# A change to a kernel

A Trainium2 kernel in raw Bass. Each change is traced through the code before it is run; then its result is given, and at the end why.

## The inputs

From the reference program:

~~~python
D_MODEL = 1024
BATCH = 1
SEQ = 512
DEPTH = 1
DN_HEADS = 8
DN_HEAD_DIM = 128
DN_WIDTH = DN_HEADS * DN_HEAD_DIM
CONV_K = 5
CHUNK = 64
MLA_HEADS = 8
Q_LORA = 512
KV_LORA = 256
NOPE_DIM = 128
ROPE_DIM = 64
V_DIM = 128
QK_DIM = NOPE_DIM + ROPE_DIM
MLA_WIDTH = MLA_HEADS * V_DIM
ROPE_THETA = 10000.0
Q_BLOCK = 128
N_EXPERTS = 16
CAPACITY_FACTOR = 2
D_EXPERT = 1024
N_BRANCHES = 2
N_MOD = 6
EPS = 1e-6
IN_SPLITS = (3 * DN_WIDTH,
             DN_WIDTH,
             2 * DN_HEADS,
             2 * DN_HEADS,
             Q_LORA,
             KV_LORA,
             ROPE_DIM,
             N_BRANCHES * D_MODEL)
N_IN = sum(IN_SPLITS)
DEPTH_2 = 2
MIX_WIDTH = D_MODEL
CONV_A_WIDTH = MIX_WIDTH // 4
DIFF_WIDTH = MIX_WIDTH // 2
CONF_WIDTH = MIX_WIDTH - CONV_A_WIDTH - DIFF_WIDTH
N_DIFF_HEADS = 4
DIFF_HEAD_DIM = DIFF_WIDTH // (2 * N_DIFF_HEADS)
DIFF_V_DIM = 2 * DIFF_HEAD_DIM
SHORT_CONV_K = 3
CONF_CONV_K = 31
RMS_EPS = 1e-6
LN_EPS = 1e-5
def setup_inputs(seed=0):
    out = dict(first_inputs(seed))
    for name, value in second_inputs(seed + 1).items():
        if name != "x":
            out[name + "_2"] = value
    return out
def setup_inputs(seed=0):
    import zlib
    import numpy as np
    out = dict(_drawn_inputs(seed))
    spreads = {}
    factors = {'g_mix': 3.314,
     'dn_o_gain': 3.682,
     'q_gain': 8.0,
     'kv_gain': 4.433,
     'g_ffn': 3.352,
     'glu_b_2': 6.726,
     'conf_dw_b_2': 3.529,
     'conf_ln_g_2': 6.58,
     'conf_ln_b_2': 7.772,
     'lam_k1_2': 4.737,
     'lam_k2_2': 8.0,
     'diff_subln_g_2': 4.528,
     'ffn_norm_g_2': 3.172,
     'final_norm_g_2': 2.824}
    for name, (base, spread) in spreads.items():
        noise = np.random.default_rng([zlib.crc32(name.encode()), seed]).standard_normal(out[name].shape)
        drawn = base * np.exp(spread * noise) if base else spread * noise
        out[name] = __import__('jax').numpy.asarray(drawn.astype(out[name].dtype))
    for name, factor in factors.items():
        out[name] = (out[name] * factor).astype(out[name].dtype)
    return out
~~~

## The kernel

This version passes the check below. Parts that the changes do not touch are left out, as marked.

~~~python
from contextlib import ExitStack
import numpy as np
import concourse.bass as bass
from concourse import mybir
F32 = mybir.dt.float32
I32 = mybir.dt.int32
F32R = mybir.dt.float32r
ALU = mybir.AluOpType
ACT = mybir.ActivationFunctionType
AX_X = mybir.AxisListType.X
P = 128
SEQ, DM = 512, 1024
TT = SEQ // P
KD = DM // P
EPS, LN_EPS = 1e-6, 1e-5
HEADS, HD = 8, 128
CONV_K = 5
NOPE, ROPE, VD = 128, 64, 128
QK = NOPE + ROPE
Q_LORA, KV_LORA = 512, 256
EXPERTS, CAP = 16, 64
PAIRS = EXPERTS // 2
LAYERS = 2
FB = 2816 // P
CONF_K = 31
MAGIC = 12582912.0
TWO_PI_HI = 6.28125
TWO_PI_MID = float(np.float32(2 * np.pi - 6.28125))
TWO_PI_LO = float(2 * np.pi - 6.28125 - np.float32(2 * np.pi - 6.28125))
PI_IN = 3.1415925
RING = 8
RAW = 4
N_MOD1 = 0
N_LATENT = N_MOD1 + 8
N_MERGE = N_LATENT + 3
N_OUT = N_MERGE + 16
N_EXPERT = N_OUT + 4
PER_PAIR, PER_LAYER = 24, 48
N_LAYER = N_EXPERT + PAIRS * PER_PAIR
M_IN, M_OUT, M_UP = 0, 11, 15
M_DOWN = M_UP + FB
C_B, C_CQ, C_CKV, C_KR, C_GATES = 4096, 4128, 4640, 4896, 4960
R_C, R_BMOD, R_GMIX, R_GFFN, R_QG, R_KVG, R_OG, R_A = 0, 8, 56, 64, 72, 76, 78, 79
L_MIX, L_FFN, L_GLU, L_DWB, L_LNG, L_LNB, L_SC, L_SUB, L_DW, L_ROWS = 0, 8, 16, 20, 22, 24, 26, 32, 33, 95
def build(nc, A, out):
    ctx = ExitStack()
    sems = {}
    def sem(name):
        if name not in sems:
            sems[name] = ctx.enter_context(nc.semaphore(name))
        return sems[name]
    with ctx:
        base = nc.sbuf_base + (-nc.sbuf_base) % 64
        top = nc.sbuf_usable_end
        def at(name, offset, shape, dt=F32):
            return nc.alloc_sbuf_tensor_at(name, shape, dt, offset=base + offset)
        class Region:
            def __init__(self, start, end):
                self.pos, self.end = start, end
            def __call__(self, name, shape, dt=F32):
                t = at(name, self.pos, shape, dt)
                self.pos += 4 * int(np.prod(shape[1:]))
                self.pos += (-self.pos) % 32
                assert self.pos <= self.end, (name, self.pos, self.end)
                return t
# ... lines 66 to 68 left out
        HT_AT = everything.pos
        hT = everything("hT", [P, KD, SEQ])
        XN_AT = everything.pos
        xn = everything("xn", [P, TT, DM])
        XN_END = everything.pos
# ... lines 74 to 84 left out
        gt2_b = everything("gt2_b", [P, DM])
        o_tok = at("o_tok", GT2_AT, [P, TT, P])
        q_sq = at("q_sq", GT2_AT + 2048, [P, SEQ])
        ROUTER_AT = everything.pos
        w_router = everything("w_router", [P, KD, EXPERTS])
        SMALL_AT = everything.pos
# ... lines 91 to 97 left out
        ARENA, ARENA_END = everything.pos, everything.end
        bank = [ctx.enter_context(nc.psum_tensor(f"bank{i}", [P, 512], F32)) for i in range(8)]
# ... lines 100 to 106 left out
        HEADW_AT = r.pos
# ... lines 108 to 158 left out
        level_blk = sr("level_blk", [P, 7, P])
        assert sr.pos <= HEADW_AT + 16384 + 6144 + 4096 + 4096 + 2048
        gt1_b = at("gt1_b", ARENA_END - 4096, [P, DM])
        r = Region(HEADW_AT, ARENA_END - 4096)
        mla_wq = r("mla_wq", [P, 4, 2 * QK])
        mla_wkv = r("mla_wkv", [P, 2, 512])
        oT_mla = r("oT_mla", [P, HEADS, SEQ])
        MERGE_AT = r.pos
# ... lines 167 to 178 left out
        psums = r("psums", [P, 2])
        pinv = r("pinv", [P, 2])
        pT = at("pT", XN_AT, [P, 2, TT, SEQ])
        cqn = at("cqn", XN_AT, [P, TT, 512])
        ckvn = at("ckvn", XN_AT + 8192, [P, TT, 256])
        r = Region(MERGE_AT, ARENA_END - 4096)
        mT = r("mT", [P, KD, SEQ])
        sig = r("sig", [P, 2, 2, SEQ])
        part = r("part", [P, 2, 2, SEQ])
        upd = r("upd", [P, 256])
        r = Region(ARENA, ARENA_END - 8192)
        onehot = r("onehot", [P, TT, 9 * P])
        YE_AT = r.pos
        ye = r("ye", [P, PAIRS, DM])
        xeT = r("xeT", [P, KD, P])
        hid = r("hid", [P, DM])
        hidT = r("hidT", [P, KD, P])
        slot_tok = r("slot_tok", [P, TT, EXPERTS])
        iota64 = r("iota64", [P, 64])
        iota_p = r("iota_p", [P, 1])
        scat = at("scat", HT_AT, [P, PAIRS, SEQ])
        upd2 = r("upd2", [P, 512])
        r = Region(YE_AT, ARENA_END - 8192)
        aff = r("aff", [P, TT, EXPERTS])
        amax = r("amax", [P, TT])
        asum = r("asum", [P, TT])
        affT = r("affT", [EXPERTS, SEQ])
        work = r("work", [EXPERTS, 2, SEQ])
        zeros16 = r("zeros16", [EXPERTS, SEQ])
        slotT = r("slotT", [EXPERTS, SEQ])
        top8 = r("top8", [EXPERTS, 8, 8])
        pair_sel = r("pair_sel", [EXPERTS, PAIRS, P])
        gate_b = r("gate_b", [P, 2, SEQ])
        r = Region(ARENA, ARENA_END - 8192)
        ffn_hT = r("ffn_hT", [P, FB, SEQ])
        ffn_sg = r("ffn_sg", [P, 4, SEQ])
        gfin_b = at("gfin_b", ARENA_END - 8192, [P, DM])
        gfin2_b = at("gfin2_b", ARENA_END - 4096, [P, DM])
        rows_l = r("rows_l", [L_ROWS, P])
        lam_in = r("lam_in", [P, 4, 64])
# ... lines 219 to 227 left out
        AFTER_FFN = r.pos
        squares = at("squares", HT_AT, [P, TT, DM])
        hT_hi = at("hT_hi", HT_AT, [P, KD, SEQ], F32R)
        yT_hi = at("yT_hi", XN_AT, [P, KD, SEQ], F32R)
# ... lines 232 to 235 left out
        for i in range(2):
            slot = (N_LAYER + RAW + 2 * i) % RING
            w_hi.append(at(f"w_hi{i}", slot * 8192, [P, 2048], F32R))
            w_lo.append(at(f"w_lo{i}", (slot + 1) * 8192, [P, 2048], F32R))
        r = Region(ARENA, ARENA + 4 * FB * SEQ)
        glu = r("glu", [P, 2, 30 + SEQ])
        conf = r("conf", [P, 2, SEQ])
# ... lines 243 to 255 left out
        PARTS_AT = r.pos
# ... lines 257 to 267 left out
        ONCE = {
# ... lines 269 to 286 left out
        def reached(eng, name):
            eng.wait_ge(step[name], step_count[name])
        EACH_TURN = {
# ... lines 290 to 319 left out
        def in_turn(eng, name, turn):
            per_turn, place = turn_place[name]
            eng.wait_ge(once_a_turn[name], turn * per_turn + place)
        block = ctx.enter_context(nc.Block())
        def arrived(eng, n, it=0, per=0):
            eng.wait_ge(landed[n % RING], it * (16 * per // RING) + 16 * (n // RING + 1))
        def parts_ready(eng, m, l):
            eng.wait_ge(lo_ready, l * PER_LAYER + RAW + m + 1)
        def parts_free(eng, m, l):
            eng.wait_ge(parts_used, l * PER_LAYER + m + 1)
        def split_k(w, m):
            return w[m % 2][:, :].rearrange("p (k n) -> p k n", k=KD)
        def split_wide(w, m):
            return w[m % 2][:, :].rearrange("p (k n) -> p k n", k=2)
        def kview(n):
            return ring[n % RING][:, :].rearrange("p (k n) -> p k n", k=KD)
        def wide(n):
            return ring[n % RING][:, :].rearrange("p (k n) -> p k n", k=2)
        def kcols(w, c0, n):
            return w[:, c0:c0 + n].rearrange("(k p) n -> p k n", p=P)
# ... lines 340 to 342 left out
        def _(sp):
            def load(n, dst, src, it=0, per=0, slots=1):
                if slots and (n >= RING or per):
                    sp.wait_ge(chunk_used, it * per + (n - RING + slots))
                sp.dma_start(dst, src).then_inc(landed[n % RING], 16)
            def load_head(h, parts, landed_in):
                for s in parts:
                    src = heads_w[:, :, s, bass.ds(h, 1), :] if not isinstance(h, int) else heads_w[:, :, s, h:h + 1, :]
                    sp.dma_start(head_w[:, :, s * HD:(s + 1) * HD].unsqueeze(2), src).then_inc(landed_in, 16)
            def load_qkv(h):
                load_head(h, range(3), sem("qkv_w_in"))
            def load_z(h):
                load_head(h, range(3, 4), sem("z_w_in"))
            def load_mla(i):
                c = bass.ds(i * (2 * QK), 2 * QK) if not isinstance(i, int) else slice(0, 2 * QK)
                sp.dma_start(mla_wq[:], A["w_uq"][0][:, c].rearrange("(k p) n -> p k n", p=P)).then_inc(sem("mla_w_in"), 16)
                c = bass.ds(i * 512, 512) if not isinstance(i, int) else slice(0, 512)
                sp.dma_start(mla_wkv[:], A["w_ukv"][0][:, c].rearrange("(k p) n -> p k n", p=P)).then_inc(sem("mla_w_in"), 16)
# ... lines 361 to 366 left out
            def load_mod2(h):
                src = w_mod[:, 2048:].rearrange("(k p) (h n) -> p k h n", p=P, h=HEADS)
                src = src[:, :, bass.ds(h, 1), :] if not isinstance(h, int) else src[:, :, h:h + 1, :]
                sp.dma_start(mod2_w[:].unsqueeze(2), src).then_inc(sem("mod2_w_in"), 16)
            sp.wait_ge(chunk_used, N_LATENT)
            load_mod2(0)
# ... lines 373 to 386 left out
            load_mla(0)
            sp.dma_start(gt1_b[:], A["b_mod"][0:1, 2048:3072].to_broadcast([P, DM])).then_inc(sem("gate_b_in"), 16)
            sp.dma_start(gt2_b[:], A["b_mod"][0:1, 5120:6144].to_broadcast([P, DM])).then_inc(sem("gate_b_in"), 16)
            with sp.Fori(1, HEADS // 2) as i:
                in_turn(sp, "mla_w_used", i - 1)
# ... lines 392 to 403 left out
            with sp.Fori(0, PAIRS) as pair:
                n = N_EXPERT
                for w in (A["w_gate"][0], A["w_up"][0], A["w_down"][0]):
                    for j in range(4):
                        for a in range(2):
                            src = w[bass.ds(pair * 2 + a, 1), j * 256:(j + 1) * 256, :].rearrange("e (k p) n -> p (e k) n", p=P)
                            load(n, wide(n), src, pair, PER_PAIR)
                            n += 1
            def load_raw(m, src, l, chunks=1):
                if chunks:
                    sp.wait_ge(lo_ready, l * PER_LAYER + m + chunks)
                dst = raw[m % RAW][:, :].rearrange("p (k n) -> p k n", k=2 if m >= M_DOWN else KD)
                sp.dma_start(dst, src).then_inc(raw_landed[m % RAW], 16)
            for l in range(LAYERS):
                m = M_IN
# ... lines 419 to 441 left out
        def _(pool):
# ... lines 443 to 478 left out
            with pool.Fori(0, HEADS) as h:
                pool.wait_ge(sem("head_done"), 1)
                in_turn(pool, "head_q_ready", h)
                def scaled(dst, src, qty, d):
                    col = head_q[:, qty, :].rearrange("p (t d) -> p t d", d=2)[:, :, d:d + 1].to_broadcast([P, TT, P])
                    return pool.tensor_tensor(dst[:, d], src[:], col, ALU.mult)
                def level(lv):
                    mask = level_mask[:, lv:lv + 1, :].to_broadcast([P, TT, P])
                    pool.tensor_tensor(solve_S[:, lv % 2], l_neg[:], mask, ALU.mult).then_inc(sem("S_ready"), 1)
# ... lines 488 to 508 left out
            pool.wait_ge(sem("x_ready"), 1)
            pool.memset(onehot[:, :, PAIRS * P:], 0.0)
            pool.iota(iota64[:], pattern=[[1, 64]], base=0, channel_multiplier=0, allow_small_or_imprecise_dtypes=True)
            for a in range(2):
                pool.drain()
                pool.iota(iota_p[a * 64:a * 64 + 64, :], pattern=[[0, 1]], base=0, channel_multiplier=1,
                          allow_small_or_imprecise_dtypes=True)
            pool.drain()
            pool.memset(pair_sel[:], 0.0)
            pool.memset(zeros16[:], 0.0)
            pool.drain()
            sel = pair_sel[:].rearrange("k r (a n) -> k r a n", a=2)
            pool.affine_select(out=sel, in_=sel, pattern=[[-2, PAIRS], [-1, 2], [0, 64]], compare_op=ALU.not_equal,
                               fill=1.0, base=0, channel_multiplier=1)
            pool.drain().then_inc(step["route_consts"], 1)
            pool.wait_ge(chunk_used, N_LAYER - RING + RAW)
            pool.sem_inc(lo_ready, RAW)
            pool.wait_ge(sem("x_ready"), 2)
            pool.memset(causal[:], 0.0)
            pool.memset(ones[:], 1.0)
            pool.drain()
            pool.affine_select(out=causal[:], in_=causal[:], pattern=[[-1, P]], compare_op=ALU.is_ge, fill=-1e30,
                               base=0, channel_multiplier=1)
            pool.drain().then_inc(step["block2_consts"], 1)
            with pool.Fori(0, LAYERS) as l:
                for m in range(PER_LAYER):
                    pool.wait_ge(hi_ready, l * PER_LAYER + m + 1)
                    pool.tensor_tensor(w_lo[m % 2][:], raw[m % RAW][:], w_hi[m % 2][:].bitcast(F32), ALU.subtract).then_inc(lo_ready, 1)
                    if m == M_OUT + 1:
                        in_turn(pool, "o2_rstd", l)
                        for hd in range(3):
                            o = o2_pairs[hd // 2][:, hd % 2]
                            r4 = rstd[:, hd * TT:(hd + 1) * TT].unsqueeze(2).to_broadcast([P, TT, P])
                            pool.tensor_tensor(o, o, r4, ALU.mult).then_inc(sem("o2_scaled"), 1)
        @block.scalar
        def _(act):
            def copy(dst, src):
                return act.activation(dst, src, ACT.Copy)
            def flat(ap):
                return ap.rearrange("(r p) -> r p", p=P)
            def row_rms(scratch, t):
                act.activation(scratch[:, t, :], x[:, t, :], ACT.Square, accum_out=ss[:, t:t + 1])
                act.drain()
                act.activation(rms[:, t:t + 1], ss[:, t:t + 1], ACT.Sqrt, scale=1.0 / DM, bias=eps_col[:, 0:1]).then_inc(sem("rms_ready"), 1)
            def norm_sums(n):
                for t in range(TT):
                    if isinstance(n, int) and n == 0:
                        act.wait_ge(sem("x_in"), 16 * TT)
                        row_rms(xn, t)
                    else:
                        act.wait_ge(sem("x_tile"), (n - 1) * TT + t + 1)
                        row_rms(squares, t)
            rows = ((R_C, A["c"][0]), (R_BMOD, A["b_mod"][0]), (R_GMIX, A["g_mix"][0]), (R_GFFN, A["g_ffn"][0]),
# ... lines 562 to 587 left out
            def norm_turned(n, gain, shift):
                for k in range(1, KD, 2):
                    act.wait_ge(sem("turned"), n * KD + k + 1)
                    act.activation(hT[:, k, :], bank[4 + k % 4][:], ACT.Identity, scale=gain(k),
                                   bias=0.0 if shift is None else shift(k)).then_inc(sem("hT_act"), 1)
# ... lines 593 to 610 left out
            def keep_raw(h, s):
                act.wait_ge(sem("qkv_done"), h * 3 + s + 1)
                copy(qkv_raw[:, s, :], bank[0 if s == 1 else 1][:]).then_inc(sem("raw_ready"), 1)
            def convolved(h, s):
                act.wait_ge(sem("conv_done"), h * 3 + s + 1)
                act.activation(conv_out[:, s, :], conv_out[:, s, :], ACT.Silu).then_inc(sem("silu_done"), 1)
            def q_squared():
                act.drain()
                act.activation(q_sq[:], conv_out[:, 0, :], ACT.Square).then_inc(sem("q_sq_ready"), 1)
            def flat_rows(ap):
                return ap.rearrange("p t n -> p (t n)")
# ... lines 622 to 696 left out
            with act.Fori(0, HEADS // 2) as i:
# ... lines 698 to 703 left out
                def evac_probs(n):
                    act.wait_ge(sem("p_turned"), i * 8 + n + 1)
                    dst = pT[:, n // 4, :, (n % 4) * P:(n % 4 + 1) * P]
                    copy(dst, bank[4 + n % 2][:].rearrange("p (k q) -> p k q", k=TT)).then_inc(sem("pT_ready"), 1)
# ... lines 708 to 716 left out
                for a in range(2):
                    act.wait_ge(sem("pv_done"), i * 2 + a + 1)
                    last = copy(oT_mla[:, bass.ds(i * 2 + a, 1), :].rearrange("p a n -> p (a n)"), bank[6 + a][:])
                last.then_inc(sem("mla_free"), 1)
            with act.Fori(0, 2) as half:
                for c in range(2):
                    for j in range(2):
# ... lines 724 to 734 left out
            act.drain().then_inc(step["aff_exp"], 1)
            for g in range(PAIRS):
                act.wait_ge(sem("scat_rows"), g + 1)
                if g >= 2:
                    act.wait_ge(sem("scat_ready"), g - 1)
                copy(gate_b[:, g % 2, :], bank[2 * (g % 2) + 1][:]).then_inc(sem("gate_b_ready"), 1)
            act.dma_start(gfin_b[:], A["g_final"].rearrange("(a n) -> a n", a=1).to_broadcast([P, DM])).then_inc(sem("gfin_in"), 16)
            act.dma_start(gfin2_b[:], A["final_norm_g_2"].rearrange("(a n) -> a n", a=1).to_broadcast([P, DM])).then_inc(sem("gfin_in"), 16)
            def gathered(n):
                act.wait_ge(sem("gather_done"), n)
                for k in range(4, 8):
                    last = act.activation(xeT[:, k, :], bank[5][:, (k - 4) * P:(k - 3) * P], ACT.Identity,
                                          scale=mod_g2[:, k:k + 1], bias=mod_sh2[:, k:k + 1])
                last.then_inc(sem("xeT_act"), 1)
            gathered(1)
            with act.Fori(0, PAIRS) as pair:
                in_turn(act, "gate_done", pair)
                for hf in range(2):
                    act.activation(hid[:, hf * 512:(hf + 1) * 512], bank[hf][:], ACT.Silu).then_inc(sem("silu_hid"), 1)
                gathered(pair + 2)
                act.wait_ge(sem("hid_turned"), pair * 2 + 1)
                copy(hidT[:, 0:4, :].rearrange("p k n -> p (k n)"), bank[0][:]).then_inc(sem("hidT_act"), 1)
                in_turn(act, "down_done", pair)
                copy(ye[:, bass.ds(pair, 1), 0:512].rearrange("p a n -> p (a n)"), bank[6][:]).then_inc(sem("ye_act"), 1)
            for t in range(TT):
                act.wait_ge(sem("x_tile"), TT + t + 1)
                row_rms(xn, t)
            act.sem_inc(sem("rows_l_free"), 1)
            reached(act, "block2_consts")
            copy(ident_r[:], ident[:])
            copy(causal_r[:], causal[:]).then_inc(step["mask_parts"], 1)
            def split(m):
                act.wait_ge(raw_landed[m % RAW], l * (16 * PER_LAYER // RAW) + 16 * (m // RAW + 1))
                parts_free(act, m, l)
                copy(w_hi[m % 2][:], raw[m % RAW][:]).then_inc(hi_ready, 1)
            def turned_hi(n, gain):
                for k in range(KD):
                    act.wait_ge(sem("turned"), (n + 2) * KD + k + 1)
                    act.activation(hT_hi[:, k, :], bank[4 + k % 4][:], ACT.Copy, scale=gain(k)).then_inc(sem("hT_hi_ready"), 1)
            def split_hid(j):
                act.wait_ge(sem("ffn_hid"), l * FB + 2 * j + 2)
                parts_free(act, M_DOWN + j, l)
                copy(ffn_hi[:, j % 2], ffn_hT[:, 2 * j:2 * j + 2, :]).then_inc(sem("ffn_hi_ready"), 1)
            with act.Fori(0, LAYERS) as l:
                split(0)
                split(1)
# ... lines 781 to 784 left out
                for r0, name in rows:
                    n = A[name].shape[1] // P
                    act.dma_start(rows_l[r0:r0 + n, :], A[name][bass.ds(l, 1)].rearrange("l (r p) -> (l r) p", p=P))\
                        .then_inc(sem("rows_l_in"), 16)
                for r0, name in ((L_SC, "short_conv_w_2"), (L_DW, "conf_dw_w_2")):
                    n = A[name].shape[1] * 2
                    act.dma_start(rows_l[r0:r0 + n, :], A[name][bass.ds(l, 1)].rearrange("l j (b p) -> (l j b) p", p=P))\
                        .then_inc(sem("rows_l_in"), 16)
                for j, name in enumerate(("lam_q1_2", "lam_k1_2", "lam_q2_2", "lam_k2_2")):
                    act.dma_start(lam_in[:, j, :], A[name][bass.ds(l, 1)].to_broadcast([P, 64])).then_inc(sem("rows_l_in"), 16)
                norm_sums(l * 2 + 3)
                in_turn(act, "cols_l_ready", l)
# ... lines 797 to 806 left out
                def evac_turned(j):
                    for b in range(4):
                        act.wait_ge(sem("qk2_turned"), l * 8 + j * 4 + b + 1)
                        act.activation((q2T, k2T)[j][:, b, :], bank[(4 if j == 0 else 0) + b][:], ACT.Copy,
                                       scale=0.125 if j == 0 else 1.0).then_inc(sem("qk2T_ready"), 1)
# ... lines 812 to 820 left out
                def exps(n):
                    w = (n % 4 + 1) * P
                    for m in range(2):
                        j = (n % 2) * 2 + m
                        act.wait_ge(sem("nmax2_ready"), l * 32 + 2 * n + m + 1)
                        act.activation(p2[:, j, 0:w], bank[j][:, 0:w], ACT.Exp, bias=nmax2[:, j:j + 1],
                                       accum_out=psum2[:, j:j + 1]).then_inc(sem("exp2_done"), 1)
                def evac_a(n):
                    w = n % 4 + 1
                    act.wait_ge(sem("a_turned"), l * 16 + n + 1)
                    copy(aT[:, n % 2, 0:w, :], bank[4][:, 0:w * P].rearrange("p (k q) -> p k q", k=w))\
                        .then_inc(sem("aT_ready"), 1)
                def evac_o(n):
                    act.wait_ge(sem("pv2_done"), l * 16 + n + 1)
                    src = bank[5 + n % 2][:, 0:P]
                    act.activation(o2_pairs[n // 8][:, n // 4 % 2, n % 4, :], src, ACT.Copy, scale=pinv2[:, n, 0:1])
                    act.activation(rot[n // 8][:, n % 8 // 4, n % 4 * P:(n % 4 + 1) * P], src, ACT.Square, scale=pinv2[:, n, 0:1],
                                   accum_out=ss[:, n:n + 1]).then_inc(sem("o2_ready"), 1)
# ... lines 839 to 896 left out
        def _(pe):
            mm = pe.matmul
            def norm_turn(n, parts=None):
                for k in range(KD):
                    if k == 0:
                        pe.wait_ge(sem("xn_ready"), n + 1)
                    if k >= 4 and parts is not None:
                        pe.wait_ge(sem("hT_lo_ready"), parts * KD + k - 3)
                    elif k >= 4:
                        pe.wait_ge(sem("hT_act" if k % 2 else "hT_dve"), n * 4 + (k - 4) // 2 + 1)
                    for t in range(TT):
                        last = pe.transpose(bank[4 + k % 4][:, t * P:(t + 1) * P], xn[:, t, k * P:(k + 1) * P], ident[:])
                    last.then_inc(sem("turned"), 1)
            def normed(n):
                pe.wait_ge(sem("hT_act"), n * 4 + 4)
                pe.wait_ge(sem("hT_dve"), n * 4 + 4)
# ... lines 913 to 947 left out
            def project(h, s, k0=0, k1=KD):
                first = isinstance(h, int) and h == 0
                if s == 0 and k0 == 0:
                    pe.wait_ge(sem("qkv_w_in"), h * 48 + 48)
                    if not first:
                        pe.wait_ge(sem("head_done"), h)
                if s == 2 and k0 == 0:
                    pe.wait_ge(sem("raw_ready"), h * 3 + 1)
                for k in range(k0, k1):
                    last = mm(bank[0 if s == 1 else 1][:], head_w[:, k, s * HD:(s + 1) * HD], hT[:, k, :], start=k == 0, stop=k == KD - 1)
                if k1 == KD:
                    last.then_inc(sem("qkv_done"), 1)
            def project_z(h):
                pe.wait_ge(sem("z_w_in"), h * 16 + 16)
                for t in range(TT):
                    for k in range(KD):
                        last = mm(bank[2][:, t * P:(t + 1) * P], hT[:, k, t * P:(t + 1) * P], head_w[:, k, 3 * HD:4 * HD],
                                  start=k == 0, stop=k == KD - 1)
                last.then_inc(sem("z_done"), 1)
            tiles = [slice(t * P, (t + 1) * P) for t in range(TT)]
            def head(h, more):
                def to_tokens(s, b):
                    pe.wait_ge(sem("silu_done"), h * 3 + s + 1)
                    for c in tiles:
                        last = pe.transpose(bank[b][:, c], conv_out[:, s, c], ident[:])
                    last.then_inc(sem("tok_done"), 1)
                def fill(s, k0, k1):
                    if more:
                        project(h + 1, s, k0, k1)
# ... lines 977 to 1114 left out
            with pe.Fori(0, HEADS // 2) as i:
# ... lines 1116 to 1144 left out
                def scores(n):
                    a, q = n // 4, n % 4
                    if n >= 4:
                        pe.wait_ge(sem("exp_done"), i * 8 + n - 3)
                    mm(bank[n % 4][:], qT[:, a, q * P:(q + 1) * P], kT[:, a, :], start=True, stop=False)
                    rs = slice(a * 64, a * 64 + 64)
                    mm(bank[n % 4][:], qrT[rs, q * P:(q + 1) * P], krT[rs, :], start=False, stop=True).then_inc(sem("sc_done"), 1)
                def turn(n):
                    pe.wait_ge(sem("p_ready"), i * 8 + n + 1)
                    if n >= 2:
                        pe.wait_ge(sem("pT_ready"), i * 8 + n - 1)
                    for k in range(TT):
                        last = pe.transpose(bank[4 + n % 2][:, k * P:(k + 1) * P], probs[:, n % 2, k * P:(k + 1) * P], ident[:])
                    last.then_inc(sem("p_turned"), 1)
                def values(a):
                    pe.wait_ge(sem("pT_ready"), i * 8 + 4 * a + 4)
                    for k in range(TT):
                        last = mm(bank[6 + a][:], v_mla[:, k, a * VD:(a + 1) * VD], pT[:, a, k, :], start=k == 0, stop=k == TT - 1)
                    last.then_inc(sem("pv_done"), 1)
# ... lines 1164 to 1220 left out
            reached(pe, "route_consts")
            for g in range(PAIRS):
                if g >= 2:
                    pe.wait_ge(sem("scat_ready"), g - 1)
                mm(bank[2 * (g % 2)][:], pair_sel[:, g, :], slotT[:], start=True, stop=True)
                mm(bank[2 * (g % 2) + 1][:], pair_sel[:, g, :], affT[:], start=True, stop=True).then_inc(sem("scat_rows"), 1)
            def gather(pair):
                for k in range(KD):
                    for t in range(TT):
                        sel = onehot[:, t, pair * P:(pair + 1) * P] if isinstance(pair, int) else onehot[:, t, bass.ds(pair * P, P)]
                        last = mm(bank[4 + k // 4][:, k % 4 * P:(k % 4 + 1) * P], xn[:, t, k * P:(k + 1) * P], sel,
                                  start=t == 0, stop=t == TT - 1)
                last.then_inc(sem("gather_done"), 1)
            pe.wait_ge(sem("onehot_ready"), 1)
            gather(0)
            pe.wait_ge(sem("scat_ready"), PAIRS)
            with pe.Fori(0, PAIRS) as pair:
                def chunk_pair(n, first, lhs, banks, j):
                    for a in range(2):
                        arrived(pe, n + a, pair, PER_PAIR)
                    for kk in range(2):
                        for hf in range(2):
                            for a in range(2):
                                last = mm(bank[banks + hf][a * 64:a * 64 + 64, :], lhs[:, 2 * j + kk, a * 64:a * 64 + 64],
                                          wide(n + a)[:, kk, hf * 512:(hf + 1) * 512], start=2 * j + kk == 0, stop=2 * j + kk == 7)
                                if kk == 1 and hf == 1:
                                    last.then_inc(chunk_used, 1)
                n = N_EXPERT
                pe.wait_ge(sem("xeT_act"), pair + 1)
                pe.wait_ge(sem("xeT_dve"), pair + 1)
                for j in range(4):
                    chunk_pair(n + 2 * j, j == 0, xeT, 0, j)
                pe.drain().then_inc(once_a_turn["gate_done"], 1)
                for j in range(4):
                    chunk_pair(n + 8 + 2 * j, j == 0, xeT, 2, j)
                pe.drain().then_inc(once_a_turn["up_done"], 1)
                pe.wait_ge(sem("onehot_ready"), 2)
                gather(pair + 1)
                pe.wait_ge(sem("hid_ready"), pair * 2 + 2)
                for k in range(KD):
                    last = pe.transpose(bank[k // 4][:, k % 4 * P:(k % 4 + 1) * P], hid[:, k * P:(k + 1) * P], ident[:])
                    if k % 4 == 3:
                        last.then_inc(sem("hid_turned"), 1)
                pe.wait_ge(sem("hidT_act"), pair + 1)
                pe.wait_ge(sem("hidT_dve"), pair + 1)
                for j in range(4):
                    chunk_pair(n + 16 + 2 * j, j == 0, hidT, 6, j)
                pe.drain().then_inc(once_a_turn["down_done"], 1)
            pe.wait_ge(sem("ye_act"), PAIRS)
            pe.wait_ge(sem("ye_dve"), PAIRS)
            pe.wait_ge(sem("xeT_act"), PAIRS + 1)
            pe.wait_ge(sem("xeT_dve"), PAIRS + 1)
            for t in range(TT):
                for hf in range(2):
                    for g in range(PAIRS):
                        last = mm(bank[2 * t + hf][:], scat[:, g, t * P:(t + 1) * P], ye[:, g, hf * 512:(hf + 1) * 512],
                                  start=g == 0, stop=g == PAIRS - 1)
                    last.then_inc(sem("scattered"), 1)
            reached(pe, "block2_consts")
            def mm3(dst, a, b, start, stop, before=False):
                first = mm(dst, a[0], b[0], start=start, stop=False)
                if before:
                    first.then_inc(parts_used, 1)
                mm(dst, a[0], b[1], start=False, stop=False)
                return mm(dst, a[1], b[0], start=False, stop=stop)
            def both(ap, *idx):
                return [part[idx] for part in ap]
            h2T, y2T, hidT2 = (hT_hi, hT_lo), (yT_hi, yT_lo), (ffn_hi, ffn_lo)
            every = slice(None)
            def blocks2(dst, m, b, before=False):
                w = [split_k(part, m) for part in (w_hi, w_lo)]
                for k in range(KD):
                    last = mm3(dst, both(w, every, k, slice(b * P, (b + 1) * P)), both(h2T, every, k), k == 0, k == KD - 1,
                               before and k == 0)
                return last
            def tokens2(dst, t, src, m, before=False):
                w = [split_k(part, m) for part in (w_hi, w_lo)]
                for k in range(KD):
                    last = mm3(dst, both(src, every, k, slice(t * P, (t + 1) * P)), both(w, every, k), k == 0, k == KD - 1,
                               before and k == 0)
                return last
            pe.drain()
            pe.sem_inc(parts_used, 2)
            with pe.Fori(0, LAYERS) as l:
                m = M_IN
                pe.wait_ge(sem("x_ready"), l * 2 + 2)
# ... lines 1307 to 1343 left out
                def scores2(i):
                    hd, q = i // 4, i % 4
                    if i >= 2:
                        pe.wait_ge(sem("exp2_done"), l * 32 + 2 * (i - 2) + 2)
                    rs = slice(hd % 2 * 64, hd % 2 * 64 + 64)
                    for m in range(2):
                        b = m * 2 + hd // 2
                        sc = bank[i % 2 * 2 + m]
                        mm(sc[:, 0:(q + 1) * P], q2T[rs, b, q * P:(q + 1) * P], k2T[rs, b, 0:(q + 1) * P],
                           start=True, stop=False, skip_group_check=True)
                        mm(sc[:, q * P:(q + 1) * P], ident_r[:], causal_r[:], start=False, stop=True, skip_group_check=True)\
                            .then_inc(sem("sc2_done"), 1)
# ... lines 1356 to 1368 left out
                def turn2(i):
                    pe.wait_ge(sem("a_ready"), l * 16 + i + 1)
                    if i >= 1:
                        pe.wait_ge(sem("aT_ready"), l * 16 + i)
                    for k in range(i % 4 + 1):
                        last = pe.transpose(bank[4][:, k * P:(k + 1) * P], p2[:, i % 2 * 2, k * P:(k + 1) * P], ident[:])
                        if i == 11 and k == 0:
                            last.then_inc(parts_used, 1)
                    last.then_inc(sem("a_turned"), 1)
                def values2(i):
                    hd, q = i // 4, i % 4
                    pe.wait_ge(sem("aT_ready"), l * 16 + i + 1)
                    if i >= 2:
                        pe.wait_ge(sem("o2_ready"), l * 16 + i - 1)
                    for k in range(q + 1):
                        last = mm(bank[5 + i % 2][:, 0:P], aT[:, i % 2, k, :], v2[:, k, hd * VD:(hd + 1) * VD],
                                  start=k == 0, stop=k == q)
                    last.then_inc(sem("pv2_done"), 1)
# ... lines 1387 to 1475 left out
        def _(dve):
# ... lines 1477 to 1519 left out
            def row_scale(place, t):
                dve.wait_ge(sem("rms_ready"), place * TT + t + 1)
                dve.reciprocal(rstd[:, t:t + 1], rms[:, t:t + 1])
                dve.drain()
            def norm_scale(n, gain, shift):
                place = n if isinstance(n, int) and n < 2 else n + 1
                for t in range(TT):
                    row_scale(place, t)
                    ts(xn[:, t, :], x[:, t, :], rstd[:, t:t + 1], None, ALU.mult)
                dve.drain().then_inc(sem("xn_ready"), 1)
                if gain is None:
                    return
                norm_turned(n, gain, shift)
            def norm_turned(n, gain, shift):
                for k in range(0, KD, 2):
                    dve.wait_ge(sem("turned"), n * KD + k + 1)
                    if shift is None:
                        last = ts(hT[:, k, :], bank[4 + k % 4][:], gain(k), None, ALU.mult)
                    else:
                        last = ts(hT[:, k, :], bank[4 + k % 4][:], gain(k), shift(k), ALU.mult, ALU.add)
                    last.then_inc(sem("hT_dve"), 1)
# ... lines 1541 to 1573 left out
            def conv_columns(h):
                copy(conv_col[:].unsqueeze(3), cols_b[:].rearrange("p (j s h) -> p j s h", j=CONV_K, s=3)[:, :, :, bass.ds(h, 1)])
# ... lines 1576 to 1589 left out
            def head(h, more):
# ... lines 1591 to 1620 left out
                dve.wait_ge(sem("S_ready"), h * 7 + 1)
                tt(solve_Y[:], solve_S[:, 0], ident[:].unsqueeze(1).to_broadcast([P, TT, P]), ALU.add).then_inc(sem("eye_ready"), 1)
                for lv in range(1, 7):
                    mask = half_mask[:, lv - 1:lv, :].to_broadcast([P, TT, P])
# ... lines 1625 to 1732 left out
                def row_max(n):
                    dve.wait_ge(sem("sc_done"), i * 8 + n + 1)
                    dve.tensor_reduce(nmax[:, n % 2:n % 2 + 1], bank[n % 4][:], AX_X, ALU.max)
                    dve.drain()
                    ts(nmax[:, n % 2:n % 2 + 1], nmax[:, n % 2:n % 2 + 1], -float(QK) ** -0.5, None, ALU.mult).then_inc(sem("nmax_ready"), 1)
# ... lines 1738 to 1765 left out
                        dve.sem_inc(sem("x_tile"), 1)
# ... lines 1767 to 1775 left out
            dve.drain()
            tt(aff[:], aff[:], asum[:].unsqueeze(2).to_broadcast([P, TT, EXPERTS]), ALU.mult)
            dve.drain().then_inc(step["aff_ready"], 1)
            reached(dve, "aff_turned")
# ... lines 1780 to 1799 left out
            def one_hot(e0, e1):
                for t in range(TT):
                    n = e1 - e0
                    last = tt(onehot[:, t, e0 * 64:e1 * 64].rearrange("p (e s) -> p e s", e=n),
                              slot_tok[:, t, e0:e1].unsqueeze(2).to_broadcast([P, n, 64]),
                              iota64[:].unsqueeze(1).to_broadcast([P, n, 64]), ALU.is_equal)
                last.then_inc(sem("onehot_ready"), 1)
            one_hot(0, 2)
            for g in range(PAIRS):
                dve.wait_ge(sem("gate_b_ready"), g + 1)
                stt(scat[:, g, :], bank[2 * (g % 2)][:], iota_p[:], gate_b[:, g % 2, :], ALU.is_equal, ALU.mult)\
                    .then_inc(sem("scat_ready"), 1)
            one_hot(2, EXPERTS)
            def gathered(n):
                dve.wait_ge(sem("gather_done"), n)
                for k in range(4):
                    last = ts(xeT[:, k, :], bank[4][:, k * P:(k + 1) * P], mod_g2[:, k:k + 1], mod_sh2[:, k:k + 1], ALU.mult, ALU.add)
                last.then_inc(sem("xeT_dve"), 1)
            gathered(1)
            with dve.Fori(0, PAIRS) as pair:
                in_turn(dve, "up_done", pair)
                for hf in range(2):
                    dve.wait_ge(sem("silu_hid"), pair * 2 + hf + 1)
                    c = slice(hf * 512, hf * 512 + 512)
                    tt(hid[:, c], hid[:, c], bank[2 + hf][:], ALU.mult).then_inc(sem("hid_ready"), 1)
                gathered(pair + 2)
                dve.wait_ge(sem("hid_turned"), pair * 2 + 2)
                copy(hidT[:, 4:8, :].rearrange("p k n -> p (k n)"), bank[1][:]).then_inc(sem("hidT_dve"), 1)
                in_turn(dve, "down_done", pair)
                copy(ye[:, bass.ds(pair, 1), 512:1024].rearrange("p a n -> p (a n)"), bank[7][:]).then_inc(sem("ye_dve"), 1)
            for t in range(TT):
                for hf in range(2):
                    dve.wait_ge(sem("scattered"), 2 * t + hf + 1)
                    c = slice(hf * 512, hf * 512 + 512)
                    tt(upd2[:], bank[2 * t + hf][:], gt2_b[:, c], ALU.mult)
                    dve.drain()
                    tt(x[:, t, c], x[:, t, c], upd2[:], ALU.add)
                    dve.drain()
                dve.drain().then_inc(sem("x_tile"), 1)
            dve.wait_ge(sem("gfin_in"), 32)
            for t in range(TT):
                row_scale(2, t)
                stt(x[:, t, :], x[:, t, :], rstd[:, t:t + 1], gfin_b[:], ALU.mult, ALU.mult)
                dve.drain().then_inc(sem("x_tile"), 1)
            dve.memset(glu[:, :, 0:30], 0.0)
            dve.memset(prod[:, :, 0:2], 0.0)
            dve.drain()
            dve.drain().then_inc(sem("x_ready"), 1)
            for l in range(LAYERS):
                lam_init = 0.8 - 0.6 * float(np.exp(-0.3 * l))
                dve.memset(lam_c[:, l, 0:1], lam_init)
# ... lines 1851 to 1854 left out
            def turned_lo(n, gain):
                for k in range(KD):
                    dve.wait_ge(sem("hT_hi_ready"), n * KD + k + 1)
                    stt(hT_lo[:, k, :], bank[4 + k % 4][:], gain(k), hT_hi[:, k, :].bitcast(F32), ALU.mult, ALU.subtract)\
                        .then_inc(sem("hT_lo_ready"), 1)
            with dve.Fori(0, LAYERS) as l:
                in_turn(dve, "rows_l_turned", l)
                copy(cols_l[:], bank[0][:, 0:L_ROWS])
# ... lines 1863 to 1874 left out
                in_turn(dve, "lam_exp", l)
                copy(lam_s[:, 2:4].unsqueeze(1), lam_c[:, bass.ds(l, 1), :])
                tt(lam_i[:, 0:1], lam_s[:, 1:2], lam_s[:, 0:1], ALU.subtract)
                dve.drain()
# ... lines 1879 to 1885 left out
                def long_conv(first, last_tap):
                    for j in range(first, last_tap):
                        dve.drain()
                        for b in range(2):
                            w = cols_l[:, L_DW + 2 * j + b:L_DW + 2 * j + b + 1]
                            if j == 0:
                                ts(conf[:, b, :], glu[:, b, 0:SEQ], w, cols_l[:, L_DWB + b:L_DWB + b + 1], ALU.mult, ALU.add)
                            else:
                                stt(conf[:, b, :], glu[:, b, j:j + SEQ], w, conf[:, b, :], ALU.mult, ALU.add)
# ... lines 1895 to 1909 left out
                def row_max2(n):
                    w = (n % 4 + 1) * P
                    for m in range(2):
                        j = n % 2 * 2 + m
                        dve.wait_ge(sem("sc2_done"), l * 32 + 2 * n + m + 1)
                        dve.tensor_reduce(nmax2[:, j:j + 1], bank[j][:, 0:w], AX_X, ALU.max, negate=True).then_inc(sem("nmax2_ready"), 1)
                def combine(n):
                    w, j = (n % 4 + 1) * P, n % 2 * 2
                    dve.wait_ge(sem("exp2_done"), l * 32 + 2 * n + 2)
                    dve.reciprocal(pinv2[:, n, :], psum2[:, j:j + 2])
                    dve.drain()
                    stt(mix2[:, n % 2:n % 2 + 1], psum2[:, j:j + 1], lam_i[:, 0:1], pinv2[:, n, 1:2], ALU.mult, ALU.mult)
                    dve.drain()
                    stt(p2[:, j, 0:w], p2[:, j + 1, 0:w], mix2[:, n % 2:n % 2 + 1], p2[:, j, 0:w], ALU.mult, ALU.add).then_inc(sem("a_ready"), 1)
# ... lines 1924 to 1979 left out
                for c in range(4):
                    for t in range(TT):
# ... lines 1982 to 1984 left out
                        if c == 3:
                            dve.drain().then_inc(sem("x_tile"), 1)
                dve.drain().then_inc(sem("x_ready"), 1)
                norm_scale(l * 2 + 3, None, None)
                turned_lo(l * 2 + 1, lambda k: cols_l[:, L_FFN + k:L_FFN + k + 1])
                def hid_lo(j):
                    dve.wait_ge(sem("ffn_hi_ready"), l * (FB // 2) + j + 1)
                    tt(ffn_lo[:, j % 2], ffn_hT[:, 2 * j:2 * j + 2, :], ffn_hi[:, j % 2].bitcast(F32), ALU.subtract)\
                        .then_inc(sem("ffn_lo_ready"), 1)
# ... lines 1994 to 2000 left out
                for t in range(TT):
                    for hf in range(2):
                        c = slice(hf * 512, hf * 512 + 512)
                        tt(x[:, t, c], x[:, t, c], bank[2 * t + hf][:], ALU.add)
                    dve.drain().then_inc(sem("x_tile"), 1)
                dve.drain().then_inc(sem("x_ready"), 1)
            for t in range(TT):
                row_scale(3 + 2 * LAYERS, t)
                stt(x[:, t, :], x[:, t, :], rstd[:, t:t + 1], gfin2_b[:], ALU.mult, ALU.mult).then_inc(sem("y_ready"), 1)
_INS = ['x', 'c', 'positions', 'w_mod', 'b_mod', 'g_mix', 'w_in', 'conv_w', 'a_log', 'dt_bias', 'dn_o_gain', 'q_gain', 'w_uq',
# ... lines 2011 to 2014 left out
def kernel(**inputs):
# ... lines 2016 to 2024 left out
    for name, a in arrays.items():
        args[name] = nc.dram_tensor(f"in_{name}", a.shape, _mybir.dt.from_np(a.dtype), kind="ExternalInput").ap()
    out = nc.dram_tensor("out", (1, SEQ, DM), _mybir.dt.float32, kind="ExternalOutput").ap()
# ... lines 2028 to 2031 left out
~~~

## The check

Each version is built for the chip and then run in the instruction-level simulator with its race detector on. The run must end, and the outputs must be finite and agree with the reference within bounds. A version can fail by a data race, a semaphore race, a deadlock, NaN or inf, wrong values, a read of memory that it has not written, or a refusal by the build. The simulator fills memory that was never written with NaN and refuses most reads of bytes that still belong to an earlier tile.

## Change 1, to the kernel above

~~~diff
--- before.py
+++ after.py
@@ -188,8 +188,8 @@
         upd = r("upd", [P, 256])
         r = Region(ARENA, ARENA_END - 8192)
         onehot = r("onehot", [P, TT, 9 * P])
-        YE_AT = r.pos
-        ye = r("ye", [P, PAIRS, DM])
+        ye = r("ye", [P, DM])
+        scat_now = r("scat_now", [P, SEQ])
         xeT = r("xeT", [P, KD, P])
         hid = r("hid", [P, DM])
         hidT = r("hidT", [P, KD, P])
@@ -197,8 +197,6 @@
         iota64 = r("iota64", [P, 64])
         iota_p = r("iota_p", [P, 1])
         scat = at("scat", HT_AT, [P, PAIRS, SEQ])
-        upd2 = r("upd2", [P, 512])
-        r = Region(YE_AT, ARENA_END - 8192)
         aff = r("aff", [P, TT, EXPERTS])
         amax = r("amax", [P, TT])
         asum = r("asum", [P, TT])
@@ -521,6 +519,9 @@
             pool.affine_select(out=sel, in_=sel, pattern=[[-2, PAIRS], [-1, 2], [0, 64]], compare_op=ALU.not_equal,
                                fill=1.0, base=0, channel_multiplier=1)
             pool.drain().then_inc(step["route_consts"], 1)
+            with pool.Fori(0, PAIRS) as pair:
+                pool.wait_ge(sem("ye_ready"), pair + 1)
+                pool.tensor_copy(scat_now[:].unsqueeze(1), scat[:, bass.ds(pair, 1), :]).then_inc(sem("scat_taken"), 1)
             pool.wait_ge(chunk_used, N_LAYER - RING + RAW)
             pool.sem_inc(lo_ready, RAW)
             pool.wait_ge(sem("x_ready"), 2)
@@ -754,8 +755,6 @@
                 gathered(pair + 2)
                 act.wait_ge(sem("hid_turned"), pair * 2 + 1)
                 copy(hidT[:, 0:4, :].rearrange("p k n -> p (k n)"), bank[0][:]).then_inc(sem("hidT_act"), 1)
-                in_turn(act, "down_done", pair)
-                copy(ye[:, bass.ds(pair, 1), 0:512].rearrange("p a n -> p (a n)"), bank[6][:]).then_inc(sem("ye_act"), 1)
             for t in range(TT):
                 act.wait_ge(sem("x_tile"), TT + t + 1)
                 row_rms(xn, t)
@@ -1234,7 +1233,10 @@
             pe.wait_ge(sem("onehot_ready"), 1)
             gather(0)
             pe.wait_ge(sem("scat_ready"), PAIRS)
-            with pe.Fori(0, PAIRS) as pair:
+            def scatter(piece, dst):
+                t, hf = piece // 2, piece % 2
+                mm(dst, scat_now[:, t * P:(t + 1) * P], ye[:, hf * 512:(hf + 1) * 512], start=True, stop=True)                    .then_inc(sem("scattered"), 1)
+            def expert_pair(pair, behind):
                 def chunk_pair(n, first, lhs, banks, j):
                     for a in range(2):
                         arrived(pe, n + a, pair, PER_PAIR)
@@ -1245,16 +1247,31 @@
                                           wide(n + a)[:, kk, hf * 512:(hf + 1) * 512], start=2 * j + kk == 0, stop=2 * j + kk == 7)
                                 if kk == 1 and hf == 1:
                                     last.then_inc(chunk_used, 1)
+                def scatter_behind(piece):
+                    if behind:
+                        if piece == 0:
+                            pe.wait_ge(sem("scat_taken"), pair)
+                        if piece >= 2:
+                            pe.wait_ge(sem("x_added"), (pair - 1) * 8 + piece - 1)
+                        scatter(piece, bank[4 + piece % 2][:])
                 n = N_EXPERT
                 pe.wait_ge(sem("xeT_act"), pair + 1)
                 pe.wait_ge(sem("xeT_dve"), pair + 1)
                 for j in range(4):
                     chunk_pair(n + 2 * j, j == 0, xeT, 0, j)
+                    if j < 3:
+                        scatter_behind(j)
                 pe.drain().then_inc(once_a_turn["gate_done"], 1)
+                scatter_behind(3)
                 for j in range(4):
                     chunk_pair(n + 8 + 2 * j, j == 0, xeT, 2, j)
+                    if j < 3:
+                        scatter_behind(4 + j)
                 pe.drain().then_inc(once_a_turn["up_done"], 1)
+                scatter_behind(7)
                 pe.wait_ge(sem("onehot_ready"), 2)
+                if behind:
+                    pe.wait_ge(sem("x_added"), pair * 8)
                 gather(pair + 1)
                 pe.wait_ge(sem("hid_ready"), pair * 2 + 2)
                 for k in range(KD):
@@ -1266,16 +1283,14 @@
                 for j in range(4):
                     chunk_pair(n + 16 + 2 * j, j == 0, hidT, 6, j)
                 pe.drain().then_inc(once_a_turn["down_done"], 1)
-            pe.wait_ge(sem("ye_act"), PAIRS)
-            pe.wait_ge(sem("ye_dve"), PAIRS)
-            pe.wait_ge(sem("xeT_act"), PAIRS + 1)
-            pe.wait_ge(sem("xeT_dve"), PAIRS + 1)
-            for t in range(TT):
-                for hf in range(2):
-                    for g in range(PAIRS):
-                        last = mm(bank[2 * t + hf][:], scat[:, g, t * P:(t + 1) * P], ye[:, g, hf * 512:(hf + 1) * 512],
-                                  start=g == 0, stop=g == PAIRS - 1)
-                    last.then_inc(sem("scattered"), 1)
+            expert_pair(0, False)
+            with pe.Fori(1, PAIRS) as pair:
+                expert_pair(pair, True)
+            pe.wait_ge(sem("scat_taken"), PAIRS)
+            for piece in range(8):
+                if piece >= 4:
+                    pe.wait_ge(sem("x_added"), (PAIRS - 1) * 8 + piece - 3)
+                scatter(piece, bank[piece % 4][:])
             reached(pe, "block2_consts")
             def mm3(dst, a, b, start, stop, before=False):
                 first = mm(dst, a[0], b[0], start=start, stop=False)
@@ -1816,7 +1831,14 @@
                     last = ts(xeT[:, k, :], bank[4][:, k * P:(k + 1) * P], mod_g2[:, k:k + 1], mod_sh2[:, k:k + 1], ALU.mult, ALU.add)
                 last.then_inc(sem("xeT_dve"), 1)
             gathered(1)
-            with dve.Fori(0, PAIRS) as pair:
+            def add_scattered(pair, piece, src):
+                t, c = piece // 2, slice(piece % 2 * 512, piece % 2 * 512 + 512)
+                dve.wait_ge(sem("scattered"), pair * 8 + piece + 1)
+                tt(x[:, t, c], x[:, t, c], src, ALU.add).then_inc(sem("x_added"), 1)
+            def expert_pair(pair, behind):
+                if behind:
+                    for piece in range(8):
+                        add_scattered(pair - 1, piece, bank[4 + piece % 2][:])
                 in_turn(dve, "up_done", pair)
                 for hf in range(2):
                     dve.wait_ge(sem("silu_hid"), pair * 2 + hf + 1)
@@ -1826,16 +1848,17 @@
                 dve.wait_ge(sem("hid_turned"), pair * 2 + 2)
                 copy(hidT[:, 4:8, :].rearrange("p k n -> p (k n)"), bank[1][:]).then_inc(sem("hidT_dve"), 1)
                 in_turn(dve, "down_done", pair)
-                copy(ye[:, bass.ds(pair, 1), 512:1024].rearrange("p a n -> p (a n)"), bank[7][:]).then_inc(sem("ye_dve"), 1)
-            for t in range(TT):
                 for hf in range(2):
-                    dve.wait_ge(sem("scattered"), 2 * t + hf + 1)
                     c = slice(hf * 512, hf * 512 + 512)
-                    tt(upd2[:], bank[2 * t + hf][:], gt2_b[:, c], ALU.mult)
-                    dve.drain()
-                    tt(x[:, t, c], x[:, t, c], upd2[:], ALU.add)
-                    dve.drain()
-                dve.drain().then_inc(sem("x_tile"), 1)
+                    tt(ye[:, c], bank[6 + hf][:], gt2_b[:, c], ALU.mult)
+                dve.drain().then_inc(sem("ye_ready"), 1)
+            expert_pair(0, False)
+            with dve.Fori(1, PAIRS) as pair:
+                expert_pair(pair, True)
+            for piece in range(8):
+                add_scattered(PAIRS - 1, piece, bank[piece % 4][:])
+                if piece % 2:
+                    dve.drain().then_inc(sem("x_tile"), 1)
             dve.wait_ge(sem("gfin_in"), 32)
             for t in range(TT):
                 row_scale(2, t)
~~~

### Trace

1. Hunks in order.
 - Layout: `ye` shrinks from `[P, PAIRS, DM]` to `[P, DM]`, `scat_now` `[P, SEQ]` is new, and `upd2` and the second Region at `YE_AT` go; `aff` to `gate_b` now follow `iota_p`.
 - Pool: a loop of 8 waits `ye_ready` and copies one pair of `scat` to `scat_now`, incrementing `scat_taken`.
 - Activation: the `ye` copy from bank 6 goes, with its `down_done` wait and `ye_act`.
 - PE: `scatter` in banks 4 and 5 is put between the chunk matmuls, gated by `scat_taken` and `x_added`; pair 0 is peeled; the final scatter uses banks 0 to 3; four waits go.
 - DVE: `add_scattered` adds into `x` and increments `x_added`; `ye` is both halves of banks 6 and 7 times `gt2_b`; `ye_ready` follows a drain.

2. Space. After `onehot` the old region took 32768 + 3·4096 + 256 + 256 + 32 + 2048 = 47648 bytes. The new one takes 4096 + 2048 + 12288 + 544 = 18976, then `aff` 256, `amax` 32, `asum` 32, `affT` 2048, `work` 4096, `zeros16` 2048, `slotT` 2048, `top8` 256, `pair_sel` 4096, `gate_b` 4096: 19008 more, 37984 in all. It is smaller, so the assert holds.

3. Do the moved buffers land on live bytes? The routing buffers and `ye` used to share bytes and now do not, so that overlay only loosens. `iota64`, `pair_sel` and `zeros16` are written by Pool after `pool.wait_ge(sem("x_ready"), 1)`, and the merge buffers formerly at those addresses fed the `x` which that semaphore announces. `xeT`, `hid` and `hidT` are written only after a gather. The writers of `aff` are in left-out lines, but they work on the normed result of that same `x`.

4. First write before first read. `ye`: `tt(ye[:, c], bank[6 + hf][:], gt2_b[:, c], ALU.mult)` for hf 0 and 1 covers all 1024 columns. `scat_now`: a 512-column copy covers it. `scat` is written by DVE before `gathered(1)`, and Pool reads it only after `ye_ready` at 1, which comes from a later `dve.drain()`. `gt2_b` is now first read at the end of pair 0; its writers are left out, though the old code read it on the same engine with only `scattered` in between, a PE event that could not itself produce `gt2_b`.

5. Operand rules. Pool's `tensor_copy` moves SBUF to SBUF, `[P,1,512]` on both sides, so no PSUM is involved. Each Q7 core handles its own 16 partitions, and the reader is PE through a semaphore, so the lack of order between cores does not bite. Each DVE product or add takes one PSUM input and one SBUF input, within the one-PSUM-input rule in the Trainium skill's PSUM page. The scatter matmul has K = 128, M = 128, N = 512: one full bank.

6. Is `scat_now` or `ye` overwritten while PE reads it? Pair 1: DVE runs `add_scattered(0, piece)` for all eight pieces, the last waiting `scattered` ≥ 0·8 + 7 + 1 = 8. Only then does it write `ye` and raise `ye_ready` to 2, and Pool copies pair 1 on that value. All eight reads of pair 0's `scat_now` and `ye` are complete by then. Pair 4 needs `scattered` ≥ 32 before `ye_ready` becomes 5, and pair 7 needs 56 before 8. The write follows the reads each time.

7. PE reads `ye` after waiting only `scat_taken`. DVE increments `ye_ready` on a drain, Pool waits for it before its copy, and the copy increments `scat_taken`. For pair 1, `pe.wait_ge(sem("scat_taken"), pair)` asks for 1, which carries pair 0's `ye` along with pair 0's `scat_now`. The chain is transitive.

8. Banks 4 and 5 in pair 1. At its head PE waits `xeT_act` ≥ 2 and `xeT_dve` ≥ 2, so gather(1)'s results are out of both banks. Piece 0 goes to bank 4 and piece 1 to bank 5. Piece 2 waits `x_added` ≥ 0 + 1, so piece 0 has been added; piece 7 waits 6, so piece 5 has been. Before gather(2) PE waits `x_added` ≥ 8. In pair 7, piece 2 waits 49 and the gather waits 56. DVE reads one bank while PE fills the other, and Activation's bank 5 read for `gathered` precedes piece 1. No shared-bank access is left open.

9. Could PE and DVE block each other? In pair 1 DVE takes pieces 0 to 7 before `up_done`. PE issues 0, 1, 2 in the gate chunks, 3 after `gate_done`, 4 to 6 in the up chunks and 7 after `up_done`. Every PE wait is for a piece two earlier, which DVE adds without waiting for anything newer. Activation's `silu` needs only `gate_done`. Piece 0 needs Pool's copy, which needs `ye_ready` 1 from the end of pair 0's DVE body. That body needs `down_done` of pair 0, and PE gives it before pair 1 starts. No cycle appears.

10. Does the Pool loop hold up what follows it? Next is `pool.wait_ge(chunk_used, N_LAYER - RING + RAW)`, then `lo_ready`, which starts the raw loads of the later layers. The loop ends with `ye_ready` 8, after pair 7's down product; no printed expert instruction needs `lo_ready`, and `route_consts` is raised before the loop. The loads start later, nothing more.

11. The removed waits. `ye_act` guarded bank 6 and `ye`; both halves are now read by DVE. In pair p+1 PE writes banks 6 and 7 only after `hidT_dve` ≥ p + 2, which DVE raises after pair p's `ye`. `xeT_act` ≥ 9 and `xeT_dve` ≥ 9 guarded banks 4 and 5 after gather(8). The final scatter now avoids those banks. Activation runs `gathered(9)` before pair 7's `hidT_act`, which PE waits for at 8; ScalarE is a strict FIFO. DVE runs its `gathered(9)` before `hidT_dve` 8. Later uses of banks 4 and 5 are therefore covered.

12. The final scatter: banks 0 and 1 were emptied by `hidT_act` and `hidT_dve` at 8, and banks 2 and 3 by `hid_ready` ≥ 16. Piece 4 reuses bank 0 after `x_added` ≥ 56 + 1, and piece 7 reuses bank 3 after 60. DVE reads `bank[piece % 4]`, the same mapping. `x_tile` rises after pieces 1, 3, 5 and 7: four increments as before, each on a drain after both halves of tile t.

13. Accumulation and values. Scatters use `start=True, stop=True` on whole banks 4 and 5, while the open gate and up groups are in banks 0 to 3, so no zero region is shared. Scaling columns of `ye` by `gt2_b` before the token product equals scaling afterwards, apart from fp32 rounding. Each pair is added to `x` once: pairs 0 to 6 behind the next pair, pair 7 at the end. The same `x` piece recurs only after the pair's DVE drain, so no stale read arises.

14. Reuse of `HT_AT` and `xn`. Activation writes `xn` as scratch after `x_tile`, which implies scatters issued after gather(8); matmuls finish in order. `squares` and `hT_hi` overwrite `scat` after `x_tile`, hence after `scat_taken` 8. Pool's reads are ordered before them.

15. Peeling and counters. Pair 0 as a plain integer gives `arrived` the same counts, and gather(1) takes the integer branch. Seven loop turns plus the peeled one keep `chunk_used`, `gate_done`, `up_done` and `down_done` increments at their old totals. Each new semaphore has one incrementing engine.

16. Weighing. No fault was found. The riskiest access is the single-buffered `scat_now` and `ye`, closed by `dve.wait_ge(sem("scattered"), pair * 8 + piece + 1)` standing before the next `ye_ready`. The remaining doubt is `gt2_b`'s unseen writers and any unseen use of a removed name. The forecast is that the version passes.

Verdict before the run: it passes the check (chance of passing: 88 in 100).

### Result

The version passed the check. It also gave the right result on a Trainium2 chip.

## Why change 1 passed

A near version failed with a data race:

~~~text
RaceCondition: Single-core race (core 0)
WRITE(gate_b_180) without proper synchronization with prior op READ(slot_tok_167) which is DVE instruction #928, but this WRITE is only synchronized with DVE instructions through #926.
Prior Instruction I-9097 : DVE TensorTensor out=[dt.float32@onehot_161_set:[[4608, 128], [1, 128]]] in=[dt.float32@slot_tok_167_set:[[64, 128], [1, 2], [0, 64]], dt.float32@iota64_168_set:[[64, 128], [0, 2], [1, 64]]] op=AluOpType.is_equal 
[cut]
~~~

From that version to this one:

~~~diff
--- before.py
+++ after.py
@@ -189,5 +189,4 @@
         r = Region(ARENA, ARENA_END - 8192)
         onehot = r("onehot", [P, TT, 9 * P])
-        YE_AT = r.pos
         ye = r("ye", [P, DM])
         scat_now = r("scat_now", [P, SEQ])
@@ -199,5 +198,4 @@
         iota_p = r("iota_p", [P, 1])
         scat = at("scat", HT_AT, [P, PAIRS, SEQ])
-        r = Region(YE_AT, ARENA_END - 8192)
         aff = r("aff", [P, TT, EXPERTS])
         amax = r("amax", [P, TT])
~~~

The version could most easily have broken in the arena layout. Shrinking `ye` from 32768 bytes to 4096 moves everything behind it down. The near version kept `r = Region(YE_AT, ARENA_END - 8192)`, so the routing buffers restarted at `ye`.

Counted from `YE_AT`, its `slot_tok` lies at 18432 to 18688 and its `gate_b` at 14912 to 19008. They overlap. Activation's `copy(gate_b[:, g % 2, :], ...)` then overwrites bytes that DVE's `one_hot(0, 2)` still reads. For g below 2 it waits only `scat_rows`, which does not follow `one_hot(0, 2)`. The message names exactly this pair: a write of `gate_b` against a DVE `is_equal` read of `slot_tok` over 2 experts, synchronized only through #926 where #928 was needed. The second half of `gate_b`, 16960 to 19008, holds `slot_tok`, so the write is likely that of g = 1.

Here the restart is gone, so `aff` to `gate_b` follow `iota_p` and share no bytes with `slot_tok`. The original kernel kept the restart safely because its `ye` filled 32768 bytes: the routing buffers end at 19008, inside it, while `slot_tok` began at 45056. The deciding rule, that overlapping accesses by two engines, one of them a write, need a semaphore path, comes from the message; the addresses come from the code.

The trace in hindsight. The forecast was right. Step 3 decided it, with step 2's sizes: "The routing buffers and `ye` used to share bytes and now do not". The totals 47648, 18976, 19008 and 37984 recount correctly. Step 16 ranked `scat_now` and `ye` as riskiest, whereas the near run shows the placement of the routing buffers was a real hazard.

Step 9 is false in "Every PE wait is for a piece two earlier": piece 0 waits `scat_taken`, and before the gather `pe.wait_ge(sem("x_added"), pair * 8)` waits for piece 7. DVE adds piece 7 before its `up_done` wait, so no cycle follows.

Step 4 is false in "with only `scattered` in between": the old read of `gt2_b` stood after the whole loop, so the waits of seven more pairs, `silu_hid` from Activation among them, lay in between as well. Steps 3 and 4 also say that the writers of `aff` and `gt2_b` are left out, but `tt(aff[:], aff[:], ...)` and `sp.dma_start(gt2_b[:], ...)` are printed.

Step 3 on the first writers of `aff` and former merge bytes, and step 4 on the other writers of `gt2_b`, rested on left-out lines; the passing result settles those doubts for the check.

To carry over. When a buffer that other buffers overlay is shrunk, recompute the byte ranges of every region restarted at its address, and look, for each new pair that overlaps, for a semaphore path or, on one engine, an explicit drain, and check that it comes after the last read of the bytes overwritten.
